# A change to a kernel

A Trainium2 kernel in Tile. Each change is traced through the code before it is run; then its result is given, and at the end why.

## The inputs

From the reference program:

~~~python
D_MODEL = 1024
BATCH = 1
SEQ = 256
DEPTH = 2
N_MEM = 256
POOL_WIDTH = 256
POOL_GROUPS = 4
POOL_GROUP_DIM = POOL_WIDTH // POOL_GROUPS
POOL_WINDOWS = (2, 4, 8, 16)
DA_HEADS = 4
DA_HEAD_DIM = 64
DA_V_DIM = 2 * DA_HEAD_DIM
DA_WIDTH = DA_HEADS * DA_V_DIM
CA_HEADS = 4
CA_HEAD_DIM = 64
CA_WIDTH = CA_HEADS * CA_HEAD_DIM
IN_SPLITS = (POOL_WIDTH, POOL_WIDTH + DA_WIDTH, POOL_WIDTH + 2 * DA_WIDTH, POOL_WIDTH + 3 * DA_WIDTH)
IN_WIDTH = POOL_WIDTH + 3 * DA_WIDTH + CA_WIDTH
N_BRANCH = 3
D_FF = 2816
ROPE_THETA = 500000.0
ROPE_DIM = DA_HEAD_DIM // 4
Q_BLOCK = 128
NORM_EPS = 1e-6
LAMBDA_STD = 0.1
kernel_name = "hybrid_pool_diffattn_memxattn_macaron_encoder"
_drawn_inputs = setup_inputs
def setup_inputs(seed: int = 0) -> dict:
    key = jax.random.key(seed)
    ks = jax.random.split(key, 32)
    f32 = jnp.float32
    def nrm(k, shape, fan_in):
        return jax.random.normal(k, shape, f32) * (fan_in ** -0.5)
    def gain(k, shape):
        return 1.0 + 0.05 * jax.random.normal(k, shape, f32)
    L, D = DEPTH, D_MODEL
    return {
        "x": jax.random.normal(ks[0], (BATCH, SEQ, D), f32),
        "mem": jax.random.normal(ks[1], (BATCH, N_MEM, D), f32),
        "positions": jnp.broadcast_to(jnp.arange(SEQ, dtype=jnp.int32), (BATCH, SEQ)),
        "ffn1_pre_g": gain(ks[2], (L, D)),
        "ffn1_w_up": nrm(ks[3], (L, D, 2 * D_FF), D),
        "ffn1_w_down": nrm(ks[4], (L, D_FF, D), D_FF),
        "ffn1_post_g": gain(ks[5], (L, D)),
        "mix_pre_g": gain(ks[6], (L, D)),
        "w_in": nrm(ks[7], (L, D, IN_WIDTH), D),
        "pool_w": nrm(ks[8], (L, POOL_GROUPS, POOL_GROUP_DIM, POOL_GROUP_DIM), POOL_GROUP_DIM),
        "pool_scale": gain(ks[9], (L, POOL_WIDTH)),
        "da_lambda_q1": LAMBDA_STD * jax.random.normal(ks[10], (L, DA_HEAD_DIM), f32),
        "da_lambda_k1": LAMBDA_STD * jax.random.normal(ks[11], (L, DA_HEAD_DIM), f32),
        "da_lambda_q2": LAMBDA_STD * jax.random.normal(ks[12], (L, DA_HEAD_DIM), f32),
        "da_lambda_k2": LAMBDA_STD * jax.random.normal(ks[13], (L, DA_HEAD_DIM), f32),
        "da_subln_g": gain(ks[14], (L, DA_V_DIM)),
        "mem_norm_g": gain(ks[15], (L, D)),
        "w_mem_kv": nrm(ks[16], (L, D, 2 * CA_WIDTH), D),
        "w_gate": nrm(ks[17], (L, D, N_BRANCH * D), D),
        "b_gate": 0.01 * jax.random.normal(ks[18], (L, N_BRANCH * D), f32),
        "w_br_pool": nrm(ks[19], (L, POOL_WIDTH, D), POOL_WIDTH),
        "w_br_da": nrm(ks[20], (L, DA_WIDTH, D), DA_WIDTH),
        "w_br_ca": nrm(ks[21], (L, CA_WIDTH, D), CA_WIDTH),
        "w_out": nrm(ks[22], (L, D, D), D),
        "mix_post_g": gain(ks[23], (L, D)),
        "ffn2_pre_g": gain(ks[24], (L, D)),
        "ffn2_w_up": nrm(ks[25], (L, D, 2 * D_FF), D),
        "ffn2_w_down": nrm(ks[26], (L, D_FF, D), D_FF),
        "ffn2_post_g": gain(ks[27], (L, D)),
    }
def setup_inputs(seed=0):
    import zlib
    import numpy as np
    out = dict(_drawn_inputs(seed))
    spreads = {}
    factors = {}
    for name, (base, spread) in spreads.items():
        noise = np.random.default_rng([zlib.crc32(name.encode()), seed]).standard_normal(out[name].shape)
        drawn = base * np.exp(spread * noise) if base else spread * noise
        out[name] = __import__('jax').numpy.asarray(drawn.astype(out[name].dtype))
    for name, factor in factors.items():
        out[name] = (out[name] * factor).astype(out[name].dtype)
    return out
~~~

## The kernel

This version passes the check below. Parts that the changes do not touch are left out, as marked.

~~~python
import math
from contextlib import ExitStack
import concourse.bass as bass
import concourse.tile as tile
from concourse import mybir
from concourse.masks import make_identity
from concourse._compat import with_exitstack
F32 = mybir.dt.float32
F32R = mybir.dt.float32r
BF16 = mybir.dt.bfloat16
I32 = mybir.dt.int32
AF = mybir.ActivationFunctionType
ALU = mybir.AluOpType
AX = mybir.AxisListType
P = 128
D = 1024
KT = D // P
S = 256
DEPTH = 2
D_FF = 2816
NUP = D_FF // P
NPR = NUP // 2
EPS = 1e-6
MAGIC = 12582912.0
TURN = 6.283185
HEADS = 4
QSCALE = 64 ** -0.5
WARM = 11
FINE = 5
T_DOWN = 26
T_UP = 36
T_ROPE = 13
T_SC = (242, 336)
PLAN = [[(t[0], int(t[1:])) for t in plan.split()] for plan in (
    "u2 d0 u3 d1 u4 d2 u5 d3 u6 d4 u7 d5 u8 d6 u9 d7 u10",
    "u2 d0 g3 d1 d2 u5 d3 g6 d4 d5 u8 d6 g9 d7",
)]
T_KT = (200, 222)
T_DA = (186, 210, 278, 302)
T_PV = (193, 218, 285, 310)
T_LN = (232, 324)
T_CA = (372, 396)
T_CAV = (391, 402)
N_CST = 2 * S + 16 + 80
@with_exitstack
def encoder_kernel(ctx, tc, x_d, xt_d, mem_d, memt_d, pos_d, w_d, gains_d, cols_d, lamv_d, poolw_d, cst_d, out_d):
    nc = tc.nc
    PSUM = bass.MemoryType.PSUM
    const = ctx.enter_context(tc.tile_pool(name="const", bufs=1))
    rawp = ctx.enter_context(tc.tile_pool(name="rawp", bufs=5))
    wts = ctx.enter_context(tc.tile_pool(name="wts", bufs=5))
    xts = ctx.enter_context(tc.tile_pool(name="xts", bufs=2))
    hids = ctx.enter_context(tc.tile_pool(name="hids", bufs=12))
    s4 = ctx.enter_context(tc.tile_pool(name="s4", bufs=2))
    s2 = ctx.enter_context(tc.tile_pool(name="s2", bufs=8))
    gbp = ctx.enter_context(tc.tile_pool(name="gbp", bufs=2))
    small = ctx.enter_context(tc.tile_pool(name="small", bufs=8))
    accp = ctx.enter_context(tc.tile_pool(name="accp", bufs=4, space=PSUM))
    mmp = ctx.enter_context(tc.tile_pool(name="mmp", bufs=2, space=PSUM))
    def acc_bank():
        return accp.tile([P, 512], F32, name="acc")
    def ma_bank():
        return mmp.tile([P, 512], F32, name="ma")
    def mb_bank():
        return mmp.tile([P, 512], F32, name="mb")
    def t2(shape=(P, 512), dt=F32):
        return s2.tile(list(shape), dt, name="s2")
    def sm(n):
        return small.tile([P, n], F32, name="sm")
    x = [const.tile([P, D], F32, name=f"x{c}") for c in range(2)]
    def load_x(c):
        for b in range(2):
            fs = slice(b * 512, (b + 1) * 512)
            nc.sync.dma_start(out=x[c][:, fs], in_=x_d[c * P:(c + 1) * P, fs])
    def gain(row):
        g = gbp.tile([P, D], F32, name="gain")
        nc.sync.dma_start(out=g, in_=gains_d[row].partition_broadcast(P))
        return g
# ... lines 79 to 82 left out
    def load_unit(parts=1):
        raw = rawp.tile([P, 2048], F32, name="raw")
        n = 2048 // parts
        for i in range(parts):
            nc.sync.dma_start(out=raw[:, i * n:(i + 1) * n], in_=w_d[nxt[0]][:, i * n:(i + 1) * n])
        nxt[0] += 1
        raws.append(raw)
    def next_raw():
        if not raws:
            load_unit()
        return raws.pop(0)
    def split_unit(raw, parts):
        h = wts.tile([P, 2048], F32R, name="wh")
        l = wts.tile([P, 2048], F32R, name="wl")
        n = 2048 // parts
        for s in range(parts):
            cs = slice(s * n, (s + 1) * n)
            high = nc.scalar.copy(out=h[:, cs], in_=raw[:, cs])
            low = nc.vector.tensor_tensor(out=l[:, cs], in0=raw[:, cs], in1=h.bitcast(F32)[:, cs], op=ALU.subtract)
            if nxt[1] < 2:
                first_low.append(low)
                first_high.append(high)
        nxt[1] += 1
        return h, l
    def next_unit():
        parts = 4 if fine[0] > 0 else 2
        fine[0] -= 1
        return split_unit(next_raw(), parts)
    mhalf = const.tile([P, 4], F32, name="mhalf")
    nc.gpsimd.memset(mhalf, -0.5)
    ident = const.tile([P, P], F32, name="ident")
    make_identity(nc, ident)
    def issue_after(late, early):
        for i in late:
            tc.add_manual_dep(i.ins, early.ins.name, mybir.DependencyInfo(mybir.DependencyClass.NoSync, mybir.DependencyReason.DATA),
                              reason="issue order")
    def in_order(ins):
        for early, late in zip(ins, ins[1:]):
            issue_after([late], early)
    def rsqrt(v, n, r=None):
        r = sm(n) if r is None else r
        nc.gpsimd.tensor_tensor(out=r, in0=v, in1=mhalf[:, :n], op=ALU.pow)
        return r
    def rstd_of(halves, fold=1.0, between=None, into=None, listed=False):
        s, sq = sm(2), []
        for i, h in enumerate(halves):
            junk = small.tile([P, 512], BF16, name="junk", bufs=2)
            sq.append(nc.scalar.activation(out=junk, in_=h, func=AF.Square, scale=fold / 32.0, accum_out=s[:, i:i + 1]))
        v = sm(1)
        var = nc.vector.tensor_scalar(out=v, in0=s[:, 0:1], scalar1=s[:, 1:2], scalar2=fold * fold * EPS, op0=ALU.add, op1=ALU.add)
        if between:
            between(var)
        r = rsqrt(v, 1, into)
        return (var, sq) if listed else r
    def split(ps, h, l):
        high = nc.scalar.copy(out=h, in_=ps)
        return high, nc.vector.tensor_tensor(out=l, in0=ps, in1=h.bitcast(F32), op=ALU.subtract)
    def halves(t):
        return [t[:, 0:512], t[:, 512:1024]]
    def xt_pair():
        t = xts.tile([P, 2, 2, KT, P], F32R, name="xhl")
        return t[:, 0], t[:, 1], t.rearrange("p s c k t -> p (s c) k t")
    def gained_split(out, src, col):
        high = nc.scalar.activation(out=out[0], in_=src, func=AF.Copy, scale=col)
        return high, nc.vector.scalar_tensor_tensor(out=out[1], in0=src, scalar=col, in1=out[0].bitcast(F32), op0=ALU.mult, op1=ALU.subtract)
    def load_tokens(c, b):
        t = hids.tile([P, 4, P], F32, name="hid")
        nc.sync.dma_start(out=t, in_=xt_d[c][:, b * 512:(b + 1) * 512].rearrange("p (k t) -> p k t", t=P))
        return t
    def first_tokens(c, b, t, xx):
        cols = [3 * DEPTH + 4 * b + k for k in range(4)]
        return [gained_split((xx[0][:, c, 4 * b + k, :], xx[1][:, c, 4 * b + k, :]), t[:, k, :], colt[:, cols[k]:cols[k] + 1]) for k in range(4)]
    def pre_norm(c, src, g, xx, keep):
        xh, xl, _ = xx
        xn = s4.tile([P, D], F32, name="s4")
        def gained(var):
            for b in range(2):
                fs = slice(b * 512, (b + 1) * 512)
                issue_after([nc.vector.tensor_tensor(out=xn[:, fs], in0=src[b], in1=g[:, fs], op=ALU.mult)], var)
        r = rstd_of(src, 1.0, gained)
        for b in range(2):
            fs = slice(b * 512, (b + 1) * 512)
            nc.vector.tensor_scalar(out=xn[:, fs], in0=xn[:, fs], scalar1=r, scalar2=None, op0=ALU.mult)
        def turn():
            tps = []
            for b in range(2):
                ps = mb_bank()
                for k in range(4):
                    i = 4 * b + k
                    tps.append(nc.tensor.transpose(out=ps[:, k * P:(k + 1) * P], in_=xn[:, i * P:(i + 1) * P], identity=ident))
                pv = ps.rearrange("p (k t) -> p k t", t=P)
                split(pv, xh[:, c, b * 4:b * 4 + 4, :], xl[:, c, b * 4:b * 4 + 4, :])
                if keep is not None:
                    keep[c, b] = t2()
                    nc.scalar.copy(out=keep[c, b], in_=ps)
            return tps
        return turn
    def post_norm(c, banks, g, half_step):
        ts = [t2(), t2()]
        def gained(var):
            for b in range(2):
                nc.vector.tensor_tensor(out=ts[b], in0=banks[b], in1=g[:, b * 512:(b + 1) * 512], op=ALU.mult)
        r = rstd_of(banks, 2.0 if half_step else 1.0, gained)
        for b in range(2):
            fs = slice(b * 512, (b + 1) * 512)
            nc.vector.scalar_tensor_tensor(out=x[c][:, fs], in0=ts[b], scalar=r, in1=x[c][:, fs], op0=ALU.mult, op1=ALU.add)
    def mm3(out, pairs, first=True, last=True):
        n = 3 * len(pairs)
        done = []
        i = 0
        for (ah, al), (bh, bl) in pairs:
            for lhsT, rhs in ((ah, bh), (ah, bl), (al, bh)):
                done.append(nc.tensor.matmul(out=out, lhsT=lhsT, rhs=rhs, start=(first and i == 0), stop=(last and i == n - 1)))
                i += 1
        return done
    def kview(w):
        return w[0].rearrange("p (k m) -> p k m", k=KT), w[1].rearrange("p (k m) -> p k m", k=KT)
    def form_a(out, w, ms, xx):
        wh, wl = kview(w)
        return mm3(out, [((wh[:, k, ms], wl[:, k, ms]), (xx[0][:, :, k, :], xx[1][:, :, k, :])) for k in range(KT)])
    def form_a2(out, w, ms, xx):
        wh, wl = kview(w)
        full, low = out, out[:, 0:S]
        for k in range(KT):
            todo = [(full, wh, xx[2][:, :, k, :]), (low, wl, xx[2][:, 0:2, k, :])]
            if k == KT - 1:
                todo.reverse()
            for o, ww, rhs in todo:
                nc.tensor.matmul(out=o, lhsT=ww[:, k, ms], rhs=rhs, start=(k == 0 and o is full), stop=(k == KT - 1 and o is full))
    def form_b(out, w, c, xx):
        wh, wl = kview(w)
        return mm3(out, [((xx[0][:, c, k, :], xx[1][:, c, k, :]), (wh[:, k, :], wl[:, k, :])) for k in range(KT)])
    def half_b(w, i, c, xx):
        wh, wl = (t.rearrange("p (k m) -> p k m", k=4) for t in w)
        return [((xx[0][:, c, 4 * i + k, :], xx[1][:, c, 4 * i + k, :]), (wh[:, k, :], wl[:, k, :])) for k in range(4)]
    def form_b2(out, lo, hi, c, xx):
        return mm3(out, half_b(lo, 0, c, xx) + half_b(hi, 1, c, xx))
    def rows_chunk(c, banks, todo, lhs_of, first, last):
        done = []
        for b in range(2):
            fs = slice(b * 512, (b + 1) * 512)
            for (w, kk) in todo:
                wh = w[0].rearrange("p (k m) -> p k m", k=2)
                wl = w[1].rearrange("p (k m) -> p k m", k=2)
                for k in range(2):
                    ah, al = lhs_of(c, kk, k)
                    for i, (a, ww) in enumerate(((ah, wh), (ah, wl), (al, wh))):
                        done.append(nc.tensor.matmul(
                            out=banks[b], lhsT=a, rhs=ww[:, k, fs],
                            start=(kk == first and k == 0 and i == 0),
                            stop=(kk == last and k == 1 and i == 2),
                        ))
        return done
    def tail(banks, todo, lhs_of, first, last, g_post, half_step, finish, between):
        for c in range(2):
            if banks[c] is None:
                banks[c] = [acc_bank(), acc_bank()]
            done = rows_chunk(c, banks[c], todo, lhs_of, first, last)
            if c == 0:
                between()
            if c == 1 and tps:
                issue_after(tps, done[T_DOWN])
            post_norm(c, banks[c], g_post, half_step)
            tps = finish(c)
        return tps
    def ffn(i, xx, late, kept, g_post, finish, ahead, raw_rstd=None):
        fine[0] = FINE
        hid = {}
        acc = [[None, None], [None, None]]
        def lhs_of(c, kk, k):
            return hid[kk][0][:, c, k, :], hid[kk][1][:, c, k, :]
        pending = []
        def flush(leave=0):
            while len(pending) > leave:
                pending.pop(0)()
        def down(p):
            w = next_unit()
            if p == 0:
                for c in range(2):
# ... lines 262 to 265 left out
        def turned(hn, c, ps):
            def turn():
                tp = mb_bank()
                n = 2 * len(ps)
                for u in range(n):
                    nc.tensor.transpose(out=tp[:, u * P:(u + 1) * P], in_=hn[:, u * P:(u + 1) * P], identity=ident)
                for j, p in enumerate(ps):
                    if p not in hid:
                        hid[p] = (hids.tile([P, 2, 2, P], F32R, name="hid"), hids.tile([P, 2, 2, P], F32R, name="hid"))
                    tv = tp[:, j * S:(j + 1) * S].rearrange("p (u t) -> p u t", u=2)
                    split(tv, hid[p][0][:, c], hid[p][1][:, c])
            pending.append(turn)
        def swiglu(p, c, ps):
# ... lines 279 to 282 left out
            else:
                nc.scalar.activation(out=sg, in_=ps[:, 0:S], func=AF.Silu)
                nc.vector.tensor_tensor(out=hn, in0=ps[:, S:2 * S], in1=sg, op=ALU.mult)
            turned(hn, c, [p])
        def up(p, c, ws, bank=ma_bank, leave=0):
            ps = bank()
            now = form_b2(ps, ws[0], ws[1], c, xx)
            flush(leave)
            swiglu(p, c, ps)
            return now
        def up_both(p):
            ws = (next_unit(), next_unit())
            for c in range(2):
                up(p, c, ws, leave=1 - c)
                if kept and p == 2 and c == 0:
                    token_sums()
        def product(out, at, w, first=True, last=True):
            wv = [t.rearrange("p (k m) -> p k m", k=4) for t in w]
            return mm3(out, [(at(k), (wv[0][:, k, :], wv[1][:, k, :])) for k in range(4)], first, last)
        def tokens(c, b):
            return lambda k: (xx[0][:, c, 4 * b + k, :], xx[1][:, c, 4 * b + k, :])
        def add(out, a, b):
            nc.vector.tensor_tensor(out=out, in0=a, in1=b, op=ALU.add)
        if kept:
            sums = xts.tile([P, 2, 4 * 4, P], F32R, name="xhl")
            def summed(j):
                return lambda k: (sums[:, 0, 4 * j + k, :], sums[:, 1, 4 * j + k, :])
        def token_sums():
            a11, a12, a21, a22 = (kept[c, b] for c in range(2) for b in range(2))
            s1 = t2()
            nc.vector.tensor_tensor(out=s1, in0=a22, in1=a21, op=ALU.subtract)
            nc.vector.tensor_tensor(out=a21, in0=a11, in1=a21, op=ALU.subtract)
            nc.vector.scalar_tensor_tensor(out=a11, in0=s1, scalar=-1.0, in1=a11, op0=ALU.mult, op1=ALU.subtract)
            nc.vector.scalar_tensor_tensor(out=a12, in0=a11, scalar=-1.0, in1=a12, op0=ALU.mult, op1=ALU.subtract)
            for j, t in enumerate((s1, a11, a21, a12)):
                split(t.rearrange("p (k t) -> p k t", t=P), sums[:, 0, 4 * j:4 * j + 4, :], sums[:, 1, 4 * j:4 * j + 4, :])
        def group(p):
            def turn(c, value, gate):
                nc.scalar.activation(out=gate, in_=gate, func=AF.Silu)
                nc.vector.scalar_tensor_tensor(out=value, in0=value, scalar=-1.0, in1=gate, op0=ALU.mult, op1=ALU.mult)
                turned(value, c, [p, p + 1])
            w11, w12, w22, w21 = (next_raw() for _ in range(4))
            a = ma_bank()
            product(a, tokens(0, 0), split_unit(w11, 2))
            flush()
            s = t2()
            nc.scalar.copy(out=s, in_=a)
            add(w11, w11, w12)
            d = mb_bank()
            product(d, summed(0), split_unit(w11, 2))
            flush()
            add(w11, w11, w22)
            add(w12, w12, w22)
            b = mb_bank()
            product(b, summed(1), split_unit(w11, 2))
            u2, u3 = t2(), t2()
            add(u2, s, b)
            c = ma_bank()
            product(c, summed(2), split_unit(w12, 2))
            add(u3, u2, c)
            add(u2, u2, d)
            e = ma_bank()
            product(e, tokens(0, 1), split_unit(w21, 2))
            add(s, s, e)
            v1 = t2()
            add(v1, u3, d)
            add(w21, w21, w11)
            g = ma_bank()
            f = mb_bank()
            product(f, summed(3), split_unit(w22, 2))
            add(u2, u2, f)
            turn(0, u2, s)
            product(g, tokens(1, 1), split_unit(w21, 2))
            add(u3, u3, g)
            turn(1, v1, u3)
        def up_first(p, ws):
            banks = [ma_bank(), ma_bank()]
            for j, w in enumerate(ws):
                for c in range(2):
                    mm3(banks[c], half_b(w, j, c, xx), j == 0, j == 1)
            for c in range(2):
                swiglu(p, c, banks[c])
# ... lines 365 to 396 left out
    cst = const.tile([P, N_CST], F32, name="cst")
    colt = const.tile([P, DEPTH * 3 + KT + DEPTH * KT], F32, name="colt")
    rst = const.tile([P, 2], F32, name="rst")
    rmem = const.tile([P, 2], F32, name="rmem")
    lamt = const.tile([P, DEPTH * 2], F32, name="lamt")
    lams = const.tile([P, DEPTH * 2], F32, name="lams")
    lamc = const.tile([P, DEPTH], F32, name="lamc")
    gsub = const.tile([P, DEPTH], F32, name="gsub")
    csd = const.tile([P, 2, 16], F32, name="csd")
    snd = const.tile([P, 2, 16], F32, name="snd")
    lam_init = [0.8 - 0.6 * math.exp(-0.3 * l) for l in range(DEPTH)]
    def setup():
# ... lines 409 to 411 left out
        pos_i = const.tile([P, 2], I32, name="pos_i")
# ... lines 413 to 416 left out
        pf = sm(2)
# ... lines 418 to 424 left out
        pb = const.tile([P, 2, 16], BF16, name="pb")
# ... lines 426 to 440 left out
        turns = const.tile([P, 32], F32, name="turns")
# ... lines 442 to 449 left out
        nc.vector.tensor_copy(out=csd[:, :, 8:16], in_=csd[:, :, 0:8])
    def preload(func, after):
        t = sm(1)
        i = nc.scalar.activation(out=t, in_=mhalf[:, 0:1], func=func)
        if after is not None:
            issue_after([i], after)
        return i
# ... lines 457 to 472 left out
    def lambdas():
        nc.scalar.activation(out=lamt, in_=lams, func=AF.Exp)
        for l in range(DEPTH):
            nc.vector.tensor_scalar(out=lamc[:, l:l + 1], in0=lamt[:, 2 * l:2 * l + 1], scalar1=lamt[:, 2 * l + 1:2 * l + 2],
                                    scalar2=lam_init[l], op0=ALU.subtract, op1=ALU.add)
            g = nc.vector.tensor_scalar(out=gsub[:, l:l + 1], in0=colt[:, l * 3 + 2:l * 3 + 3], scalar1=1.0 - lam_init[l], scalar2=None, op0=ALU.mult)
            issue_after([g], first_low[3])
        nc.vector.tensor_scalar(out=lamc, in0=lamc, scalar1=-1.0, scalar2=None, op0=ALU.mult)
    def transposed(a, ins):
        tp = mb_bank()
        for hh in range(2):
            for kt in range(2):
                i = hh * 2 + kt
                ins.append(nc.tensor.transpose(out=tp[:, i * P:(i + 1) * P], in_=a[:, hh, kt * P:(kt + 1) * P], identity=ident))
        at = t2((P, 2, 2, P))
        nc.scalar.copy(out=at.rearrange("p h k q -> p (h k q)"), in_=tp)
        return at
    def mem_scale():
        for c in range(2):
            m = []
            for b in range(2):
                t = hids.tile([P, 512], F32, name="hid")
                nc.sync.dma_start(out=t, in_=mem_d[c * P:(c + 1) * P, b * 512:(b + 1) * 512])
                m.append(t)
            rstd_of(m, 1.0, None, rmem[:, c:c + 1])
    def mem_gain(l):
        mm = xt_pair()
        for b in range(4):
            t = hids.tile([P, 2, 2, P], F32, name="hid")
            nc.sync.dma_start(out=t, in_=memt_d[:, b * 512:(b + 1) * 512].rearrange("p (k c t) -> p k c t", k=2, c=2))
            for i in range(2):
                k = 2 * b + i
                col = 3 * DEPTH + KT + KT * l + k
                gained_split((mm[0][:, :, k, :], mm[1][:, :, k, :]), t[:, i], colt[:, col:col + 1])
        return mm
    def mix(l, xx, late, mm, finish):
        fine[0] = FINE
        if l == 0:
            lambdas()
        colb = l * 3
        qkT = wts.tile([P, 2, 2, HEADS, P], F32, name="wh")
        qT, kT = qkT[:, 0], qkT[:, 1]
        kv = wts.tile([P, 2048], F32, name="wl")
        v = kv[:, 0:1024].rearrange("p (c m) -> p c m", c=2)
        qc = kv[:, 1024:1536].rearrange("p (t s) -> p t s", t=2)
        kc = kv[:, 1536:2048].rearrange("p (t s) -> p t s", t=2)
        held = rawp.tile([P, 2048], F32, name="raw")
        vc, up, pooled, pw = (held[:, a:b].rearrange("p (t s) -> p t s", t=2) for a, b in ((0, 512), (512, 1056), (1056, 1568), (1568, 1824)))
        nc.sync.dma_start(out=pw, in_=poolw_d[l])
        ws = [next_unit() for _ in range(4)]
        done, wait = [], []
        for c in range(2):
            qk = s4.tile([P, D], F32, name="s4")
            for p in range(2):
                ps = ma_bank()
                now = form_b2(ps, ws[2 * p], ws[2 * p + 1], c, xx)
                done += now
                if c == 0 and p == 1:
                    issue_after(late, done[T_UP])
                issue_after(wait, now[T_ROPE])
                wait = []
                nc.scalar.copy(out=qk[:, p * 512:(p + 1) * 512], in_=ps)
            g = qk.rearrange("p (g d) -> p g d", d=64)
            a = t2((P, 16, 16))
            b = t2((P, 16, 16))
            nc.vector.tensor_tensor(out=a, in0=g[:, :, 0:16], in1=csd[:, c, :].unsqueeze(1).broadcast_to([P, 16, 16]), op=ALU.mult)
            nc.vector.tensor_tensor(out=b[:, :, 0:8], in0=g[:, :, 8:16], in1=snd[:, c, 0:8].unsqueeze(1).broadcast_to([P, 16, 8]), op=ALU.mult)
            nc.vector.tensor_tensor(out=b[:, :, 8:16], in0=g[:, :, 0:8], in1=snd[:, c, 8:16].unsqueeze(1).broadcast_to([P, 16, 8]), op=ALU.mult)
            nc.vector.tensor_tensor(out=g[:, :, 0:16], in0=a, in1=b, op=ALU.add)
            for dst, off in ((qT, 0), (kT, 512)):
                tp = mb_bank()
                for h in range(HEADS):
                    wait.append(nc.tensor.transpose(out=tp[:, h * P:(h + 1) * P], in_=qk[:, off + h * P:off + (h + 1) * P], identity=ident))
                nc.scalar.copy(out=dst[:, c], in_=tp.rearrange("p (h t) -> p h t", h=HEADS))
        ws = [next_unit() for _ in range(2)]
        fill, placed = [], []
        def place(at):
            placed.append((at, []))
            return placed[-1][1]
        for c in range(2):
            ps = ma_bank()
            now = form_b2(ps, ws[0], ws[1], c, xx)
            fill += now
            issue_after(wait, now[T_ROPE])
            wait = []
            nc.scalar.copy(out=v[:, c, :], in_=ps)
        w = next_unit()
        ps = ma_bank()
        for t in range(2):
            fill += form_a(ps[:, t * S:(t + 1) * S], w, slice(t * P, (t + 1) * P), xx)
        nc.vector.memset(up[:, :, 0:8], 0.0)
        nc.vector.memset(up[:, :, S + 8:S + 16], 0.0)
        nc.scalar.copy(out=up[:, :, 8:S + 8], in_=ps.rearrange("p (t s) -> p t s", t=2))
        w = next_unit()
        ps = ma_bank()
        for t in range(2):
            fill += form_a(ps[:, t * S:(t + 1) * S], w, slice(t * P, (t + 1) * P), xx)
        nc.scalar.copy(out=qc.rearrange("p t s -> p (t s)"), in_=ps)
        def da_scores(c, ins):
            scores = [(acc_bank(), acc_bank()) for _ in range(2)]
            for h in range(HEADS):
                for m in range(2):
                    rs = slice(64 * m, 64 * m + 64)
                    ins.append(nc.tensor.matmul(out=scores[h // 2][m][:, h % 2 * S:(h % 2 + 1) * S], lhsT=qT[rs, c, h, :], rhs=kT[rs, :, h, :],
                                                start=True, stop=True))
            return scores
        def da(c, scores):
            for hp in range(2):
                z = sm(4)
                e0, e1 = softmax_exp(scores[hp], z)
                if hp == 0:
                    ob = acc_bank()
                r = sm(4)
                nc.vector.reciprocal(out=r, in_=z)
                nr = sm(2)
                nc.vector.tensor_scalar(out=nr, in0=r[:, 2:4], scalar1=lamc[:, l:l + 1], scalar2=None, op0=ALU.mult)
                for hh in range(2):
                    nc.vector.tensor_scalar(out=e0[:, hh, :], in0=e0[:, hh, :], scalar1=r[:, hh:hh + 1], scalar2=None, op0=ALU.mult)
                    nc.vector.scalar_tensor_tensor(out=e0[:, hh, :], in0=e1[:, hh, :], scalar=nr[:, hh:hh + 1], in1=e0[:, hh, :],
                                                   op0=ALU.mult, op1=ALU.add)
                at = transposed(e0, place(T_DA[2 * c + hp]))
                pv = place(T_PV[2 * c + hp])
                for hh in range(2):
                    h = 2 * hp + hh
                    for kt in range(2):
                        pv.append(nc.tensor.matmul(out=ob[:, h * P:(h + 1) * P], lhsT=at[:, hh, kt, :], rhs=v[:, kt, h * P:(h + 1) * P],
                                                   start=(kt == 0), stop=(kt == 1)))
            return ob
        def da_norm(c, ob):
            ss = sm(4)
            for h in range(HEADS):
                junk = small.tile([P, 512], BF16, name="junk", bufs=2)
                nc.scalar.activation(out=junk[:, 0:P], in_=ob[:, h * P:(h + 1) * P], func=AF.Square, scale=P ** -0.5, accum_out=ss[:, h:h + 1])
            vv = sm(4)
            nc.vector.tensor_scalar(out=vv, in0=ss, scalar1=EPS, scalar2=None, op0=ALU.add)
            r = rsqrt(vv, 4)
            on = t2((P, HEADS, P))
            nc.vector.tensor_tensor(out=on, in0=ob.rearrange("p (h e) -> p h e", h=HEADS), in1=r.unsqueeze(2).broadcast_to([P, HEADS, P]), op=ALU.mult)
            tp = mb_bank()
            ln = place(T_LN[c])
            for h in range(HEADS):
                ln.append(nc.tensor.transpose(out=tp[:, h * P:(h + 1) * P], in_=on[:, h, :], identity=ident))
            tv = tp.rearrange("p (h q) -> p h q", h=HEADS)
            nc.scalar.activation(out=yh[:, c, 2:6, :], in_=tv, func=AF.Copy, scale=gsub[:, l:l + 1])
            nc.vector.scalar_tensor_tensor(out=yl[:, c, 2:6, :], in0=tv, scalar=gsub[:, l:l + 1], in1=yh.bitcast(F32)[:, c, 2:6, :],
                                           op0=ALU.mult, op1=ALU.subtract)
        ob = da(0, da_scores(0, []))
        ws = [next_unit() for _ in range(2)]
        for c in range(2):
            ps = ma_bank()
            fill += form_b2(ps, ws[0], ws[1], c, mm)
            wait = place(T_KT[c])
            kt = pooled[:, c, :].rearrange("p (t d) -> p t d", t=2)
            nc.scalar.activation(out=kt.rearrange("p t d -> p (t d)"), in_=ps[:, 0:S], func=AF.Copy, scale=rmem[:, c:c + 1])
            nc.vector.tensor_scalar(out=vc[:, c, :], in0=ps[:, S:2 * S], scalar1=rmem[:, c:c + 1], scalar2=None, op0=ALU.mult)
            tp = mb_bank()
            for t in range(2):
                wait.append(nc.tensor.transpose(out=tp[:, t * P:(t + 1) * P], in_=kt[:, t, :], identity=ident))
            nc.scalar.copy(out=kc[:, :, c * P:(c + 1) * P], in_=tp[:, 0:S].rearrange("p (t j) -> p t j", t=2))
        yh, yl, _ = xt_pair()
        da_norm(0, ob)
        da_norm(1, da(1, da_scores(1, place(T_SC[0]))))
        scores, sc = [(acc_bank(), acc_bank()) for _ in range(2)], place(T_SC[1])
        for c in range(2):
            cs = slice(c * P, (c + 1) * P)
            for t in range(2):
                for m in range(2):
                    rs = slice(64 * m, 64 * m + 64)
                    sc.append(nc.tensor.matmul(out=scores[c][m][:, t * S:(t + 1) * S], lhsT=qc[rs, t, cs], rhs=kc[rs, t, :], start=True, stop=True))
        for c in range(2):
            z = sm(4)
# ... lines 644 to 660 left out
        W = S + 16
        pa = s4.tile([P, 2, W], F32, name="s4")
        pb = s4.tile([P, 2, W], F32, name="s4")
# ... lines 664 to 674 left out
        ps = mb_bank()
# ... lines 676 to 684 left out
        for br in range(3):
            bias = gain(l * 10 + 7 + br)
            for b in range(2):
                lo, hi = next_unit(), next_unit()
                for c in range(2):
                    ps = ma_bank()
                    fill += form_b2(ps, lo, hi, c, xx)
                    gt = hids.tile([P, 512], F32, name="hid")
                    nc.vector.tensor_tensor(out=gt, in0=ps, in1=bias[:, b * 512:(b + 1) * 512], op=ALU.add)
                    gates[br, b, c] = gt
        for at, ins in placed:
            issue_after(ins, fill[at])
        for b in range(2):
            for c in range(2):
                for br in range(3):
                    gt = gates[br, b, c]
                    sg = nc.scalar.activation(out=gt, in_=gt, func=AF.Sigmoid)
                    issue_after([sg], last_exp[0])
        preload(AF.Silu, sg)
        mg = xt_pair()
        turns = []
        ws = [(next_unit(), next_unit()) for _ in range(2)]
        spans = [(0, 2), (2, 6), (6, 8)]
        def merged(b, c):
            banks = [ma_bank(), mb_bank(), acc_bank()]
            wv = [tuple(t.rearrange("p (k m) -> p k m", k=4) for t in w) for w in ws[b]]
            for i, (k0, k1) in enumerate(spans):
                mm3(banks[i], [((yh[:, c, k, :], yl[:, c, k, :]), (wv[k // 4][0][:, k % 4, :], wv[k // 4][1][:, k % 4, :]))
                               for k in range(k0, k1)])
            if len(turns) > 1:
# ... lines 715 to 721 left out
            def turn():
                tp = mb_bank()
                for k in range(4):
                    nc.tensor.transpose(out=tp[:, k * P:(k + 1) * P], in_=ts[0][:, k * P:(k + 1) * P], identity=ident)
                tv = tp.rearrange("p (k t) -> p k t", k=4)
                split(tv, mg[0][:, c, 4 * b:4 * b + 4, :], mg[1][:, c, 4 * b:4 * b + 4, :])
            turns.append(turn)
        for c in range(2):
            for b in range(2):
                merged(b, c)
        turns.pop(0)()
        def lhs_of(c, kk, k):
            return mg[0][:, c, 2 * kk + k, :], mg[1][:, c, 2 * kk + k, :]
        g_post = gain(l * 10 + 4)
        todo = [(next_unit(), i) for i in range(4)]
        return tail([None, None], todo, lhs_of, 0, 3, g_post, False, finish, turns.pop(0))
    stages = []
    for l in range(DEPTH):
        stages += [("ffn", l, 0), ("mix", l, 2), ("ffn", l, 5)]
    preload(AF.Silu, None)
    cur = xt_pair()
    xt = {(0, 0): load_tokens(0, 0)}
    nc.sync.dma_start(out=colt, in_=cols_d)
    load_unit(4)
# ... lines 746 to 752 left out
    warm = s2.tile([P, 512], BF16, name="s2")
    nc.vector.memset(warm, 0.0)
    wb = acc_bank()
    for _ in range(WARM):
        nc.tensor.matmul(out=wb, lhsT=warm[:, 0:P], rhs=warm, start=True, stop=True)
    late = {cb: first_tokens(*cb, xt[cb], cur) for cb in ((0, 0), (1, 0), (0, 1), (1, 1))}
    kept = None
    for i, (kind, l, row) in enumerate(stages):
        nx = {}
        def finish(c):
            if i + 1 == len(stages):
                for b in range(2):
                    fs = slice(b * 512, (b + 1) * 512)
                    nc.sync.dma_start(out=out_d[c * P:(c + 1) * P, fs], in_=x[c][:, fs])
                return []
            if c == 0:
                nx["xx"] = xt_pair()
                nx["kept"] = {} if stages[i + 1][0] == "ffn" else None
                nx["g"] = gain(stages[i + 1][1] * 10 + stages[i + 1][2])
            return pre_norm(c, halves(x[c]), nx["g"], nx["xx"], nx["kept"])()
        if kind == "ffn":
            def ahead():
                if i == 0:
                    setup()
                    mem_scale()
                if row == 0:
                    nx["mem"] = mem_gain(l)
            late = ffn(i, cur, late, kept, gain(l * 10 + row + 1), finish, ahead, [rst[:, c:c + 1] for c in range(2)] if i == 0 else None)
        else:
            late = mix(l, cur, late, mem, finish)
        cur, mem, kept = nx.get("xx"), nx.get("mem"), nx.get("kept")
def _constants(np):
    c = np.zeros((P, N_CST), np.float32)
    pos = np.arange(S)
    for gi, w in enumerate((2, 4, 8, 16)):
        cnt = np.clip(pos + w // 2, 0, S) - np.clip(pos - w // 2, 0, S)
        rows = slice(64 * (gi % 2), 64 * (gi % 2) + 64)
        cols = slice((gi // 2) * S, (gi // 2 + 1) * S)
        c[rows, cols] = (1.0 / cnt).astype(np.float32)
    inv = 500000.0 ** (-np.arange(0, 16, 2) / 16.0)
    c[:, 2 * S:2 * S + 16] = np.tile(inv.astype(np.float32), 2)
    num = 0x28BE60DB9391054A7F09D5F47D4D377
    bits = 124
    rest = num
    for j in range(5):
        top = rest.bit_length()
        sh = max(top - 12, 0)
        piece = rest >> sh
        c[:, 2 * S + 16 + 16 * j:2 * S + 32 + 16 * j] = np.float32(math.ldexp(piece, sh - bits))
        rest -= piece << sh
    return c
def _pack(a, np):
    L = DEPTH
    units = []
    def cols(w, idx):
        units.append(np.ascontiguousarray(w[:, idx].reshape(KT, P, 256).transpose(1, 0, 2)).reshape(P, 2048))
    def block(w, half, col):
        units.append(np.ascontiguousarray(w[512 * half:512 * half + 512, col:col + 512].reshape(4, P, 512).transpose(1, 0, 2)).reshape(P, 2048))
    def wide(w, idx):
        both = w[:, idx]
        for half in range(2):
            block(both, half, 0)
    def rows(w, j):
        units.append(np.ascontiguousarray(w[256 * j:256 * (j + 1)].reshape(2, P, D).transpose(1, 0, 2)).reshape(P, 2048))
    def ffn(up, down, first):
        def pair(p):
            wide(up, np.r_[256 * p:256 * p + 256, D_FF + 256 * p:D_FF + 256 * p + 256])
        pair(0)
        pair(1)
        for what, p in PLAN[not first]:
            if what == "d":
                rows(down, p)
            elif what == "u":
                pair(p)
            else:
                for half, col in ((0, 0), (0, D_FF), (1, D_FF), (1, 0)):
                    block(up, half, 256 * p + col)
        for p in range(NPR - 3, NPR):
            rows(down, p)
    for l in range(L):
        ffn(a["ffn1_w_up"][l], a["ffn1_w_down"][l], l == 0)
        wi = a["w_in"][l]
        for s in (256, 768, 1280):
            wide(wi, slice(s, s + 512))
        for s in (0, 1792):
            cols(wi, slice(s, s + 256))
        wide(a["w_mem_kv"][l], slice(0, 512))
        for i in range(6):
            wide(a["w_gate"][l], slice(512 * i, 512 * i + 512))
        br = np.concatenate([a["w_br_pool"][l], a["w_br_da"][l], a["w_br_ca"][l]], axis=0)
        for i in range(2):
            wide(br, slice(512 * i, 512 * i + 512))
        for j in range(4):
            rows(a["w_out"][l], j)
        ffn(a["ffn2_w_up"][l], a["ffn2_w_down"][l], False)
    return np.stack(units)
def kernel(**inputs):
# ... lines 850 to 853 left out
    L = DEPTH
# ... lines 855 to 880 left out
    args = [nc.dram_tensor(f"in_{n}", v.shape, mybir.dt.from_np(v.dtype), kind="ExternalInput").ap() for n, v in arrays.items()]
    out = nc.dram_tensor("out", (S, D), F32, kind="ExternalOutput").ap()
# ... lines 883 to 887 left out
~~~

## The check

Each version is built for the chip and then run in the instruction-level simulator with its race detector on. The run must end, and the outputs must be finite and agree with the reference within bounds. A version can fail by a data race, a semaphore race, a deadlock, NaN or inf, wrong values, a read of memory that it has not written, or a refusal by the build. The simulator fills memory that was never written with NaN and refuses most reads of bytes that still belong to an earlier tile. Tile gives a tile its slot at its first write; tiles of one tag take their slots in the order in which the code first writes them, while other ready work may be reordered; a deadlock over slots is found when the kernel is built. The race detector takes semaphore waits and drains, with what follows from them, as order. Queue order serves between TensorE's matmuls and transposes, except in the row-tile case below; on another engine it does not order a compute instruction's write after an earlier compute instruction's read, whatever the distance. It also counts as data races, when nothing orders them, two engines on one PSUM bank and 32-partition quadrant, reads included; two matmuls from different row tiles of one tiling mode into one bank and quadrant; and two Pool instructions in which different Q7 cores both read or both write the same 16 partitions, the cores being counted from each operand's start partition. A wait on an engine's compute instruction covers its earlier compute instructions. Most reads of SBUF or PSUM bytes last written under another tensor's name are refused, padding included.

## Change 1, to the kernel above

~~~diff
--- before.py
+++ after.py
@@ -29,13 +29,13 @@
 FINE = 5
 T_DOWN = 26
 T_UP = 36
-T_ROPE = 13
+T_ROPE = (13, 40)
 T_SC = (242, 336)
 PLAN = [[(t[0], int(t[1:])) for t in plan.split()] for plan in (
     "u2 d0 u3 d1 u4 d2 u5 d3 u6 d4 u7 d5 u8 d6 u9 d7 u10",
     "u2 d0 g3 d1 d2 u5 d3 g6 d4 d5 u8 d6 g9 d7",
 )]
-T_KT = (200, 222)
+T_KT = (152, 174)
 T_DA = (186, 210, 278, 302)
 T_PV = (193, 218, 285, 310)
 T_LN = (232, 324)
@@ -49,7 +49,7 @@
     const = ctx.enter_context(tc.tile_pool(name="const", bufs=1))
     rawp = ctx.enter_context(tc.tile_pool(name="rawp", bufs=5))
     wts = ctx.enter_context(tc.tile_pool(name="wts", bufs=5))
-    xts = ctx.enter_context(tc.tile_pool(name="xts", bufs=2))
+    xts = ctx.enter_context(tc.tile_pool(name="xts", bufs=1))
     hids = ctx.enter_context(tc.tile_pool(name="hids", bufs=12))
     s4 = ctx.enter_context(tc.tile_pool(name="s4", bufs=2))
     s2 = ctx.enter_context(tc.tile_pool(name="s2", bufs=8))
@@ -139,8 +139,8 @@
         return high, nc.vector.tensor_tensor(out=l, in0=ps, in1=h.bitcast(F32), op=ALU.subtract)
     def halves(t):
         return [t[:, 0:512], t[:, 512:1024]]
-    def xt_pair():
-        t = xts.tile([P, 2, 2, KT, P], F32R, name="xhl")
+    def xt_pair(slot):
+        t = xts.tile([P, 2, 2, KT, P], F32R, name=("xa", "xb")[slot])
         return t[:, 0], t[:, 1], t.rearrange("p s c k t -> p (s c) k t")
     def gained_split(out, src, col):
         high = nc.scalar.activation(out=out[0], in_=src, func=AF.Copy, scale=col)
@@ -217,6 +217,25 @@
         return [((xx[0][:, c, 4 * i + k, :], xx[1][:, c, 4 * i + k, :]), (wh[:, k, :], wl[:, k, :])) for k in range(4)]
     def form_b2(out, lo, hi, c, xx):
         return mm3(out, half_b(lo, 0, c, xx) + half_b(hi, 1, c, xx))
+    def product(out, at, w):
+        wv = [t.rearrange("p (k m) -> p k m", k=4) for t in w]
+        return mm3(out, [(at(k), (wv[0][:, k, :], wv[1][:, k, :])) for k in range(4)])
+    def tokens_of(xx, c, b):
+        return lambda k: (xx[0][:, c, 4 * b + k, :], xx[1][:, c, 4 * b + k, :])
+    def add(out, a, b):
+        nc.vector.tensor_tensor(out=out, in0=a, in1=b, op=ALU.add)
+    def sums_tile(slot):
+        sums = xts.tile([P, 2, 4 * 4, P], F32R, name=("xa", "xb")[slot])
+        return sums, lambda j: (lambda k: (sums[:, 0, 4 * j + k, :], sums[:, 1, 4 * j + k, :]))
+    def token_sums(kept, sums):
+        a11, a12, a21, a22 = (kept[c, b] for c in range(2) for b in range(2))
+        s1 = t2()
+        nc.vector.tensor_tensor(out=s1, in0=a22, in1=a21, op=ALU.subtract)
+        nc.vector.tensor_tensor(out=a21, in0=a11, in1=a21, op=ALU.subtract)
+        nc.vector.scalar_tensor_tensor(out=a11, in0=s1, scalar=-1.0, in1=a11, op0=ALU.mult, op1=ALU.subtract)
+        nc.vector.scalar_tensor_tensor(out=a12, in0=a11, scalar=-1.0, in1=a12, op0=ALU.mult, op1=ALU.subtract)
+        for j, t in enumerate((s1, a11, a21, a12)):
+            split(t.rearrange("p (k t) -> p k t", t=P), sums[:, 0, 4 * j:4 * j + 4, :], sums[:, 1, 4 * j:4 * j + 4, :])
     def rows_chunk(c, banks, todo, lhs_of, first, last):
         done = []
         for b in range(2):
@@ -245,7 +264,7 @@
             post_norm(c, banks[c], g_post, half_step)
             tps = finish(c)
         return tps
-    def ffn(i, xx, late, kept, g_post, finish, ahead, raw_rstd=None):
+    def ffn(slot, xx, late, kept, g_post, finish, ahead, raw_rstd=None):
         fine[0] = FINE
         hid = {}
         acc = [[None, None], [None, None]]
@@ -295,27 +314,11 @@
             for c in range(2):
                 up(p, c, ws, leave=1 - c)
                 if kept and p == 2 and c == 0:
-                    token_sums()
-        def product(out, at, w, first=True, last=True):
-            wv = [t.rearrange("p (k m) -> p k m", k=4) for t in w]
-            return mm3(out, [(at(k), (wv[0][:, k, :], wv[1][:, k, :])) for k in range(4)], first, last)
+                    token_sums(kept, sums)
         def tokens(c, b):
-            return lambda k: (xx[0][:, c, 4 * b + k, :], xx[1][:, c, 4 * b + k, :])
-        def add(out, a, b):
-            nc.vector.tensor_tensor(out=out, in0=a, in1=b, op=ALU.add)
+            return tokens_of(xx, c, b)
         if kept:
-            sums = xts.tile([P, 2, 4 * 4, P], F32R, name="xhl")
-            def summed(j):
-                return lambda k: (sums[:, 0, 4 * j + k, :], sums[:, 1, 4 * j + k, :])
-        def token_sums():
-            a11, a12, a21, a22 = (kept[c, b] for c in range(2) for b in range(2))
-            s1 = t2()
-            nc.vector.tensor_tensor(out=s1, in0=a22, in1=a21, op=ALU.subtract)
-            nc.vector.tensor_tensor(out=a21, in0=a11, in1=a21, op=ALU.subtract)
-            nc.vector.scalar_tensor_tensor(out=a11, in0=s1, scalar=-1.0, in1=a11, op0=ALU.mult, op1=ALU.subtract)
-            nc.vector.scalar_tensor_tensor(out=a12, in0=a11, scalar=-1.0, in1=a12, op0=ALU.mult, op1=ALU.subtract)
-            for j, t in enumerate((s1, a11, a21, a12)):
-                split(t.rearrange("p (k t) -> p k t", t=P), sums[:, 0, 4 * j:4 * j + 4, :], sums[:, 1, 4 * j:4 * j + 4, :])
+            sums, summed = sums_tile(1 - slot)
         def group(p):
             def turn(c, value, gate):
                 nc.scalar.activation(out=gate, in_=gate, func=AF.Silu)
@@ -495,67 +498,92 @@
                 nc.sync.dma_start(out=t, in_=mem_d[c * P:(c + 1) * P, b * 512:(b + 1) * 512])
                 m.append(t)
             rstd_of(m, 1.0, None, rmem[:, c:c + 1])
-    def mem_gain(l):
-        mm = xt_pair()
+    def mem_gain(l, slot):
+        mm = xt_pair(slot)
+        loaded = []
         for b in range(4):
             t = hids.tile([P, 2, 2, P], F32, name="hid")
             nc.sync.dma_start(out=t, in_=memt_d[:, b * 512:(b + 1) * 512].rearrange("p (k c t) -> p k c t", k=2, c=2))
+            loaded.append(t)
+        for b, t in enumerate(loaded):
             for i in range(2):
                 k = 2 * b + i
                 col = 3 * DEPTH + KT + KT * l + k
                 gained_split((mm[0][:, :, k, :], mm[1][:, :, k, :]), t[:, i], colt[:, col:col + 1])
         return mm
-    def mix(l, xx, late, mm, finish):
+    def mix(l, slot, xx, late, kept, finish):
         fine[0] = FINE
         if l == 0:
             lambdas()
         colb = l * 3
-        qkT = wts.tile([P, 2, 2, HEADS, P], F32, name="wh")
-        qT, kT = qkT[:, 0], qkT[:, 1]
         kv = wts.tile([P, 2048], F32, name="wl")
         v = kv[:, 0:1024].rearrange("p (c m) -> p c m", c=2)
         qc = kv[:, 1024:1536].rearrange("p (t s) -> p t s", t=2)
         kc = kv[:, 1536:2048].rearrange("p (t s) -> p t s", t=2)
+        sums, summed = sums_tile(1 - slot)
+        def v_half(c):
+            ps = ma_bank()
+            now = form_b2(ps, ws[0], ws[1], c, xx)
+            nc.scalar.copy(out=v[:, c, :], in_=ps)
+            return now
+        qk = [s4.tile([P, D], F32, name="s4") for _ in range(2)]
+        s, u2, u3, v1 = (qk[c][:, b * 512:(b + 1) * 512] for c in range(2) for b in range(2))
+        ws = [next_unit() for _ in range(2)]
+        done = v_half(0)
+        w11, w12, w22, w21 = (next_raw() for _ in range(4))
+        pa, pe = ma_bank(), ma_bank()
+        done += product(pa, tokens_of(xx, 0, 0), split_unit(w11, 2))
+        nc.scalar.copy(out=u2, in_=pa)
+        done += product(pe, tokens_of(xx, 0, 1), split_unit(w21, 2))
+        add(s, u2, pe)
+        issue_after(late, done[T_UP])
+        token_sums(kept, sums)
+        v_half(1)
+        add(w11, w11, w12)
+        pd = mb_bank()
+        product(pd, summed(0), split_unit(w11, 2))
+        add(w11, w11, w22)
+        add(w12, w12, w22)
+        pb = mb_bank()
+        product(pb, summed(1), split_unit(w11, 2))
+        add(u2, u2, pb)
+        add(w21, w21, w11)
+        pc = ma_bank()
+        product(pc, summed(2), split_unit(w12, 2))
+        add(u3, u2, pc)
+        add(u2, u2, pd)
+        add(v1, u3, pd)
+        pf = mb_bank()
+        product(pf, summed(3), split_unit(w22, 2))
+        add(u2, u2, pf)
+        pg = ma_bank()
+        product(pg, tokens_of(xx, 1, 1), split_unit(w21, 2))
+        qkT = wts.tile([P, 2, 2, HEADS, P], F32, name="wh")
+        qT, kT = qkT[:, 0], qkT[:, 1]
         held = rawp.tile([P, 2048], F32, name="raw")
         vc, up, pooled, pw = (held[:, a:b].rearrange("p (t s) -> p t s", t=2) for a, b in ((0, 512), (512, 1056), (1056, 1568), (1568, 1824)))
         nc.sync.dma_start(out=pw, in_=poolw_d[l])
-        ws = [next_unit() for _ in range(4)]
-        done, wait = [], []
+        placed, fill = [], []
+        def place(at):
+            placed.append((at, []))
+            return placed[-1][1]
         for c in range(2):
-            qk = s4.tile([P, D], F32, name="s4")
-            for p in range(2):
-                ps = ma_bank()
-                now = form_b2(ps, ws[2 * p], ws[2 * p + 1], c, xx)
-                done += now
-                if c == 0 and p == 1:
-                    issue_after(late, done[T_UP])
-                issue_after(wait, now[T_ROPE])
-                wait = []
-                nc.scalar.copy(out=qk[:, p * 512:(p + 1) * 512], in_=ps)
-            g = qk.rearrange("p (g d) -> p g d", d=64)
+            if c == 1:
+                add(u3, u3, pg)
+            g = qk[c].rearrange("p (g d) -> p g d", d=64)
             a = t2((P, 16, 16))
             b = t2((P, 16, 16))
             nc.vector.tensor_tensor(out=a, in0=g[:, :, 0:16], in1=csd[:, c, :].unsqueeze(1).broadcast_to([P, 16, 16]), op=ALU.mult)
             nc.vector.tensor_tensor(out=b[:, :, 0:8], in0=g[:, :, 8:16], in1=snd[:, c, 0:8].unsqueeze(1).broadcast_to([P, 16, 8]), op=ALU.mult)
             nc.vector.tensor_tensor(out=b[:, :, 8:16], in0=g[:, :, 0:8], in1=snd[:, c, 8:16].unsqueeze(1).broadcast_to([P, 16, 8]), op=ALU.mult)
             nc.vector.tensor_tensor(out=g[:, :, 0:16], in0=a, in1=b, op=ALU.add)
-            for dst, off in ((qT, 0), (kT, 512)):
+            wait = place(T_ROPE[c])
+            for dst, off, sign in ((qT, 0, 1.0), (kT, 512, -1.0)):
                 tp = mb_bank()
                 for h in range(HEADS):
-                    wait.append(nc.tensor.transpose(out=tp[:, h * P:(h + 1) * P], in_=qk[:, off + h * P:off + (h + 1) * P], identity=ident))
-                nc.scalar.copy(out=dst[:, c], in_=tp.rearrange("p (h t) -> p h t", h=HEADS))
-        ws = [next_unit() for _ in range(2)]
-        fill, placed = [], []
-        def place(at):
-            placed.append((at, []))
-            return placed[-1][1]
-        for c in range(2):
-            ps = ma_bank()
-            now = form_b2(ps, ws[0], ws[1], c, xx)
-            fill += now
-            issue_after(wait, now[T_ROPE])
-            wait = []
-            nc.scalar.copy(out=v[:, c, :], in_=ps)
+                    wait.append(nc.tensor.transpose(out=tp[:, h * P:(h + 1) * P], in_=qk[c][:, off + h * P:off + (h + 1) * P], identity=ident))
+                nc.scalar.activation(out=dst[:, c], in_=tp.rearrange("p (h t) -> p h t", h=HEADS), func=AF.Copy, scale=sign)
+        mm = mem_gain(l, 1 - slot)
         w = next_unit()
         ps = ma_bank()
         for t in range(2):
@@ -629,7 +657,7 @@
             for t in range(2):
                 wait.append(nc.tensor.transpose(out=tp[:, t * P:(t + 1) * P], in_=kt[:, t, :], identity=ident))
             nc.scalar.copy(out=kc[:, :, c * P:(c + 1) * P], in_=tp[:, 0:S].rearrange("p (t j) -> p t j", t=2))
-        yh, yl, _ = xt_pair()
+        yh, yl, _ = xt_pair(1 - slot)
         da_norm(0, ob)
         da_norm(1, da(1, da_scores(1, place(T_SC[0]))))
         scores, sc = [(acc_bank(), acc_bank()) for _ in range(2)], place(T_SC[1])
@@ -701,7 +729,7 @@
                     sg = nc.scalar.activation(out=gt, in_=gt, func=AF.Sigmoid)
                     issue_after([sg], last_exp[0])
         preload(AF.Silu, sg)
-        mg = xt_pair()
+        mg = xt_pair(slot)
         turns = []
         ws = [(next_unit(), next_unit()) for _ in range(2)]
         spans = [(0, 2), (2, 6), (6, 8)]
@@ -739,7 +767,8 @@
     for l in range(DEPTH):
         stages += [("ffn", l, 0), ("mix", l, 2), ("ffn", l, 5)]
     preload(AF.Silu, None)
-    cur = xt_pair()
+    slot = 0
+    cur = xt_pair(slot)
     xt = {(0, 0): load_tokens(0, 0)}
     nc.sync.dma_start(out=colt, in_=cols_d)
     load_unit(4)
@@ -766,8 +795,9 @@
                     nc.sync.dma_start(out=out_d[c * P:(c + 1) * P, fs], in_=x[c][:, fs])
                 return []
             if c == 0:
-                nx["xx"] = xt_pair()
-                nx["kept"] = {} if stages[i + 1][0] == "ffn" else None
+                nx["slot"] = slot if kind == "ffn" else 1 - slot
+                nx["xx"] = xt_pair(nx["slot"])
+                nx["kept"] = {}
                 nx["g"] = gain(stages[i + 1][1] * 10 + stages[i + 1][2])
             return pre_norm(c, halves(x[c]), nx["g"], nx["xx"], nx["kept"])()
         if kind == "ffn":
@@ -775,12 +805,10 @@
                 if i == 0:
                     setup()
                     mem_scale()
-                if row == 0:
-                    nx["mem"] = mem_gain(l)
-            late = ffn(i, cur, late, kept, gain(l * 10 + row + 1), finish, ahead, [rst[:, c:c + 1] for c in range(2)] if i == 0 else None)
+            late = ffn(slot, cur, late, kept, gain(l * 10 + row + 1), finish, ahead, [rst[:, c:c + 1] for c in range(2)] if i == 0 else None)
         else:
-            late = mix(l, cur, late, mem, finish)
-        cur, mem, kept = nx.get("xx"), nx.get("mem"), nx.get("kept")
+            late = mix(l, slot, cur, late, kept, finish)
+        slot, cur, kept = nx.get("slot"), nx.get("xx"), nx.get("kept")
 def _constants(np):
     c = np.zeros((P, N_CST), np.float32)
     pos = np.arange(S)
@@ -832,8 +860,9 @@
     for l in range(L):
         ffn(a["ffn1_w_up"][l], a["ffn1_w_down"][l], l == 0)
         wi = a["w_in"][l]
-        for s in (256, 768, 1280):
-            wide(wi, slice(s, s + 512))
+        wide(wi, slice(1280, 1792))
+        for half, col in ((0, 256), (0, 768), (1, 768), (1, 256)):
+            block(wi, half, col)
         for s in (0, 1792):
             cols(wi, slice(s, s + 256))
         wide(a["w_mem_kv"][l], slice(0, 512))
~~~

### Trace

1. Diff in order.
 - Constants: `T_ROPE` becomes `(13, 40)` and `T_KT` becomes `(152, 174)`; the other `T_` values stay.
 - `xts` goes from 2 buffers of `xhl` to 1 each of `xa` and `xb`; `xt_pair(slot)` picks the tag.
 - `product`, `tokens_of`, `add`, `sums_tile` and `token_sums` move out of `ffn`, which now takes `slot`.
 - `mem_gain` issues its four loads (tag `hid`) first and writes the given slot.
 - `mix` computes v first, then q and k by seven products (tags `raw`, `wh`, `wl`, `ma`, `mb`, `s4`), then rope, then the memory tokens. The transposes of rope are placed by `fill`.
 - `yh, yl` take slot `1 - slot`, and `mg` takes `slot`.
 - The driver carries `slot` and `kept`; `mem` is gone.
 - `_pack` packs v first, then four q/k blocks.

2. Space in `xts`: before, two tiles of 2*2*8*128*4 = 16384 bytes; now one `xa` and one `xb` of the same size. `sums` is 2*16*128*4 = 16384 bytes. The total is unchanged.

3. Does any tile of `xa` or `xb` need a slot still held by a reader that comes later?
 - Stage 0: `cur` is `xa`, and `finish(0)` writes `xa` again after the up products have read it.
 - Mix 0 (slot 0): `xx` is `xa`, `sums` is `xb`, `mm` is `xb` after `product(pf, summed(3), ...)`, `yh` is `xb` after the memory products, and `mg` is `xa` after the gates. `finish` then writes `xb` after `merged` has read `yh`.
 - FFN, slot 1: `sums` is `xa`, free once `mg` is read. Layer 1 repeats this with the slots exchanged.
 Each previous tile's readers come earlier in the code, so none is found.

4. Do the seven products give q and k? `u2` = a; `s` = a+e; `u2` = a+b; `u3` = a+b+c; `u2` gains d and f; `v1` = `u3`+d; `u3` gains g. That is `group` with the copy of a held in `u2`. There the second output column is negated (`scalar=-1.0`); here the second column is k, and `for dst, off, sign in ((qT, 0, 1.0), (kT, 512, -1.0))` restores it. Rope is linear, so the negated k passes through it. `u2` is `qk[0]` columns 512:1024 and `v1` the same of `qk[1]`, matching `off`. Packing `((0, 256), (0, 768), (1, 768), (1, 256))` is w11, w12, w22, w21, the order popped. The values agree.

5. Are the early products limited to ready tokens? `v_half(0)`, `tokens_of(xx, 0, 0)` and `(0, 1)` read only c = 0. `done` has 24+12+12 = 48 entries, so `done[T_UP]` with 36 is the first matmul of `pe`. The late transposes follow it, and `token_sums` follows them through `kept`. `qk[0]` reuses the `s4` slot of the c = 0 `xn`, and `qk[1]` that of c = 1. No cycle here.

6. PSUM tags. `ma`: v0, pa, pe, v1, pc, pg; v0 leaves by its copy before `pe`, pa before v1, pe by `add(s, u2, pe)` before pc, v1 before pg. `mb`: pd and pb are held together, pb leaves by `add(u2, u2, pb)`, and pf takes its slot. The rope banks follow once pd and pf are read. Two buffers suffice.

7. Length of `fill`: up 48, qc 48, memory 48, gates 12*24 = 288, total 432 (480 before, with v). The largest index is 402, so no index is out of range. `T_KT` moved by 48 with v's removal. `T_DA` did not, so the first `da` transposes wait for matmul 186 in the gates. In the `mb` order the kt banks come after both `da(0)` banks, thus after 210. Gates 144 to 210 need `raw`, `wh`, `wl`, `ma`, `hid` and `gain`, none of which waits for kt or `da` results. That closes.

8. Does the rope placement close on itself through `wh`? `wait = place(T_ROPE[c])` with c = 0 registers eight transposes at 13, and `for at, ins in placed: issue_after(ins, fill[at])` makes each depend on `fill[13]`. `fill` is empty until `fill += form_a(ps[:, t * S:(t + 1) * S], w, ...)`, whose `w = next_unit()` comes after the rope loop. `fill[13]` is k = 4, second product (13 = 3*4+1): `lhsT` is `ah` from the `wh` tile of that unit.

9. Which `wh` tile is written first? `qkT` has name `wh`. Its first write is `nc.scalar.activation(out=dst[:, c], ...)` at c = 0 inside the loop. The unit's `wh` is first written by `high = nc.scalar.copy(out=h[:, cs], ...)` from `next_unit()` after the loop. Tiles of one tag are first written in code order, so the unit's copy comes after `qkT`'s first write, free slots or not.

10. Following the chain: `qkT`'s first write reads `tp`, so it needs the c = 0 transposes. These wait for `fill[13]`. It needs the unit's `wh`. That waits for `qkT`'s first write. The chain returns to its start. Timing and bank counts do not enter it.

11. Could an earlier write of `qkT` break the cycle? Both `dst[:, 0]` writes (qT and kT) depend on transposes in the same list, and no memset or other write of `qkT` is printed. Moving the `wts.tile` call does not matter, since the slot comes at the first write. Before the change, the c = 0 transposes followed `now[T_ROPE]` of the c = 1, p = 0 product, whose four units were split before the loop. The v units came later, but `qkT` had its slot by then. So the old order had no cycle.

12. Other tags near it: `kv` (`wl`) is first written by `v_half(0)`, after its own two units and without a `fill` edge. `held` (`raw`) is first written by the `pw` load, also without one. `hid` loads in `mem_gain` wait for no `fill` entry. Only `wh` closes. The left-out lines of `softmax_exp`, `ffn` and `merged` do not touch this chain.

13. Weighing: arithmetic, slots of `xts`, banks and indices hold. The one fault is the cycle between `qkT` and the up unit's `wh` through the edge to `fill[13]`. It is certain on every schedule that keeps first writes of a tag in code order, and it is met at the build. The forecast is a deadlock.

Verdict before the run: it deadlocks (chance of passing: 14 in 100).

### Result

The version deadlocked.

~~~text
DeadlockException: Deadlock detected!
Tile gain_2798 (needed by I-2799, InstDMACopy from kernel.py::77) is waiting for a slot of tag 'gain' (without tag= or offset=, a tile's tag is its name) of pool 'gbp' (bufs=2); all of that tag's slots are held by gain_2514, gain_2656.
Tile raw_2516 (needed by I-2517, InstDMACopy from kernel.py::87) is waiting for a slot of tag 'raw' (without tag= or offset=, a tile's tag is its name) of pool 'rawp' (bufs=5); all of that tag's slots are held by raw_1931, raw_1995, raw_2059, raw_2196, raw_2208.
If the tiles on a line above must be live at the same time, raise bufs= for their tag or give some of them another tag.
  line 912, in kernel: with tile.TileContext(nc) as tc:
~~~

## Trying a fix

Steps 8 to 11 found it. `raw_2516` is the first gate unit; its five holders fit `held`, the up, `qc` and two memory units, stuck behind the up unit's `wh`; `gain_2798` queues behind. That `wh` must be first written before `qkT`, so its split moves ahead of rope.

~~~diff
--- before.py
+++ after.py
@@ -568,4 +568,5 @@
             placed.append((at, []))
             return placed[-1][1]
+        w = next_unit()
         for c in range(2):
             if c == 1:
@@ -585,5 +586,4 @@
                 nc.scalar.activation(out=dst[:, c], in_=tp.rearrange("p (h t) -> p h t", h=HEADS), func=AF.Copy, scale=sign)
         mm = mem_gain(l, 1 - slot)
-        w = next_unit()
         ps = ma_bank()
         for t in range(2):
~~~

The up unit's `wh` now precedes `qkT`, and both `T_ROPE` indices, 13 and 40, lie in that unit's 48 matmuls, so the rope transposes wait for nothing behind them. Unit order, matmul order and tile sizes stay. Its `ma` bank needs only `pc` read. The remaining risk is a second cycle among the later placements, where `T_DA` kept its indices while `fill` lost 48 entries, or a race in left-out lines; both look unlikely. Chance of passing: 83 in 100.

The patched version passed the check.

The run confirms that the patched version builds and passes every test of the check; it was not run on a chip. The patch cures the fault for the check, keeps the whole change and adds no edge: it only gives the up unit's `wh` its place before `qkT`'s. Anchoring the rope transposes to a matmul of the seven products would be another place to mend. The roles given to the five `raw` holders are an inference.

## Why change 1 failed

The rule comes from the check's terms: tiles of one tag are first written in the order in which the code writes them. An issue-order edge must therefore not make a tile's first write depend on a matmul whose operand comes later in the same tag. Before the change, `issue_after(wait, now[T_ROPE])` tied the c = 0 rope transposes to a product whose two units, `ws[0]` and `ws[1]`, were split ahead of the loop.

On a chip. The build stops while the instructions are being ordered, so no program exists and nothing reaches a chip.

The trace in hindsight. The forecast was right. Steps 8 to 10 decided it, and they hold: the placement at `fill[13]`, the order of first writes in `wh`, and the closed chain.

Step 12 says of left-out lines that they "do not touch this chain"; this rested on code not printed. Step 11 gives the c = 1, p = 0 product four units; four were split before the loop, but that product reads two of them, and the step's conclusion stands. The trace did not foresee that the message would name `gain` and `raw`. The patched version differs from the failing one only by the moved unit, so its pass settles the doubts on `xts` slots, signs and banks for the simulator.

To carry over. When instructions are newly tied to a later matmul by an issue-order edge, check whether a tile that the matmul waits for shares a tag with a tile whose first write depends on those instructions, and which of the two the code writes first.
